# A change to a kernel

A Trainium2 kernel in raw Bass. Each change is traced through the code before it is run; then its result is given, and at the end why.

## The inputs

From the reference program:

~~~python
D_MODEL = 1024
BATCH = 1
SEQ = 1024
DEPTH = 1
RET_HEADS = 4
RET_DK = 128
RET_DV = 256
GLA_HEADS = 4
GLA_DK = 128
GLA_DV = 256
GLA_GATE_RANK = 16
GLA_GATE_NORMALIZER = 16.0
CHUNK = 128
N_BRANCHES = 2
N_EXPERTS = 16
EC_CAPACITY_FACTOR = 2
D_FF = 2816
ROPE_THETA = 10000.0
NORM_EPS = 1e-6
RET_QK = RET_HEADS * RET_DK
RET_V = RET_HEADS * RET_DV
GLA_QK = GLA_HEADS * GLA_DK
GLA_V = GLA_HEADS * GLA_DV
IN_SPLITS = (RET_QK, RET_QK, RET_V, RET_V,
             GLA_QK, GLA_QK, GLA_V, GLA_V, 2 * GLA_GATE_RANK,
             N_BRANCHES * D_MODEL)
D_IN = sum(IN_SPLITS)
kernel_name = 'hybrid_retention_gla_ec_moe_encoder'
_drawn_inputs = setup_inputs
def setup_inputs(seed: int = 0) -> dict:
    key = jax.random.key(seed)
    ks = jax.random.split(key, 24)
    L, D = DEPTH, D_MODEL
    f32 = jnp.float32
    def dense(k, shape, fan_in):
        return jax.random.normal(k, shape, f32) * fan_in ** -0.5
    def gain(k, shape):
        return 1.0 + 0.02 * jax.random.normal(k, shape, f32)
    gamma0 = 1.0 - 2.0 ** (-5.0 - np.arange(RET_HEADS))
    logit0 = jnp.asarray(np.log(gamma0) - np.log1p(-gamma0), f32)
    return {
        'x': jax.random.normal(ks[0], (BATCH, SEQ, D), f32),
        'positions': jnp.broadcast_to(jnp.arange(SEQ, dtype=jnp.int32), (BATCH, SEQ)),
        'norm_mix': gain(ks[1], (L, D)),
        'w_in': dense(ks[2], (L, D, D_IN), D),
        'ret_decay_fwd': logit0 + 0.05 * jax.random.normal(ks[3], (L, RET_HEADS), f32),
        'ret_decay_bwd': logit0 + 0.05 * jax.random.normal(ks[4], (L, RET_HEADS), f32),
        'ret_norm': gain(ks[5], (L, RET_V)),
        'gla_gate_w_fwd': dense(ks[6], (L, GLA_GATE_RANK, GLA_QK), GLA_GATE_RANK),
        'gla_gate_b_fwd': 0.1 * jax.random.normal(ks[7], (L, GLA_QK), f32),
        'gla_gate_w_bwd': dense(ks[8], (L, GLA_GATE_RANK, GLA_QK), GLA_GATE_RANK),
        'gla_gate_b_bwd': 0.1 * jax.random.normal(ks[9], (L, GLA_QK), f32),
        'gla_norm': gain(ks[10], (L, GLA_V)),
        'w_branch_ret': dense(ks[11], (L, RET_V, D), RET_V),
        'w_branch_gla': dense(ks[12], (L, GLA_V, D), GLA_V),
        'w_out': dense(ks[13], (L, D, D), D),
        'norm_ffn': gain(ks[14], (L, D)),
        'w_router': dense(ks[15], (L, D, N_EXPERTS), D),
        'w_gate': dense(ks[16], (L, N_EXPERTS, D, D_FF), D),
        'w_up': dense(ks[17], (L, N_EXPERTS, D, D_FF), D),
        'w_down': dense(ks[18], (L, N_EXPERTS, D_FF, D), D_FF),
        'norm_final': gain(ks[19], (D,)),
    }
def setup_inputs(seed=0):
    import zlib
    import numpy as np
    out = dict(_drawn_inputs(seed))
    spreads = {}
    factors = {'ret_norm': 5.868,
     'gla_gate_b_fwd': 4.179,
     'gla_gate_b_bwd': 4.279,
     'gla_norm': 6.069,
     'norm_ffn': 3.961,
     'norm_final': 2.833}
    for name, (base, spread) in spreads.items():
        noise = np.random.default_rng([zlib.crc32(name.encode()), seed]).standard_normal(out[name].shape)
        drawn = base * np.exp(spread * noise) if base else spread * noise
        out[name] = jnp.asarray(drawn.astype(out[name].dtype))
    for name, factor in factors.items():
        out[name] = (out[name] * factor).astype(out[name].dtype)
    return out
~~~

## The kernel

This version passes the check below. Parts that the changes do not touch are left out, as marked.

~~~python
import itertools
from contextlib import ExitStack
import numpy as np
import concourse.bass as bass
from concourse import mybir
ALU = mybir.AluOpType
ACT = mybir.ActivationFunctionType
F32 = mybir.dt.float32
F32R = mybir.dt.float32r
I32 = mybir.dt.int32
U32 = mybir.dt.uint32
AX_X = mybir.AxisListType.X
P = 128
SEQ = 1024
D = 1024
NT = SEQ // P
KC = D // P
HEADS = 4
DK = 128
DV = 256
RANK = 16
EXPERTS = 16
D_FF = 2816
CAPACITY = 2 * SEQ // EXPERTS
EPS = 1e-6
QK_SCALE = DK ** -0.5
# ... lines 27 to 34 left out
N_CONST = 904
# ... lines 36 to 53 left out
class Chain:
    def __init__(self, eng, sem):
        self.eng, self.sem, self.base, self.n = eng, sem, 0, 0
    def start(self, base=0):
        self.base, self.n = base, 0
    def mark(self, ins):
        self.n += 1
        ins.then_inc(self.sem, 1)
    def wait(self):
        self.eng.wait_ge(self.sem, self.base + self.n)
    def link(self, ins):
        self.mark(ins)
        self.wait()
def inverse_root(nc, chain, out, root, square, scratch):
    chain.link(nc.vector.reciprocal(out, root))
    chain.link(nc.vector.tensor_tensor(scratch, out, out, ALU.mult))
    chain.link(nc.vector.tensor_tensor(scratch, scratch, square, ALU.mult))
    chain.link(nc.vector.tensor_scalar(scratch, scratch, -0.5, 1.5, ALU.mult, ALU.add))
    chain.link(nc.vector.tensor_tensor(out, out, scratch, ALU.mult))
# ... lines 73 to 79 left out
def mixer(nc, sems, x_in, x, consts, norm_mix, w_in, decay, ret_norm, positions, gate_w, gate_b, gla_norm, w_branches,
          w_out, norm_ffn, w_router, cst, store, affinity, sums, x_mid, h_mid):
    HD, SLOTS, RAW = 2 * HEADS, 3, 2
# ... lines 83 to 155 left out
    with ExitStack() as ctx:
        sb = lambda n, s, d=F32: ctx.enter_context(nc.sbuf_tensor(f"m_{n}", s, d))
        sem = lambda n: sems.enter_context(nc.semaphore(f"m_{n}"))
# ... lines 159 to 173 left out
        stat = sb("stat", [P, 6, NT])
# ... lines 175 to 187 left out
        def at(n, base, first, shape, d=F32):
# ... lines 189 to 209 left out
        x_sb = at("x", area_at, 12288, [P, NT, D])
# ... lines 211 to 215 left out
        gain_row = at("gain_row", area_at, 18432, [P, D])
# ... lines 217 to 223 left out
        gain_in = sem("gain_in")
# ... lines 225 to 229 left out
        w_loaded = [sem(f"w_loaded{s}") for s in range(RAW)]
        w_high = sem("w_high")
        w_split = sem("w_split")
# ... lines 233 to 253 left out
        rooted = sem("rooted")
# ... lines 255 to 280 left out
        stored = [(x_stored, 16 * NT)] + [(s, 16 * (NT // 4)) for s in h_stored]
# ... lines 282 to 285 left out
        dve_chain = sem("dve_chain")
# ... lines 287 to 331 left out
        block = ctx.enter_context(nc.Block())
        @block.sync
        def _(sp):
            w = w_in[0].rearrange("(c p) n -> p c n", p=P)
            def load(n):
                kind, hd, i = blocks[n]
                b, h = hd // HEADS, hd % HEADS
                if n >= RAW:
                    sp.wait_ge(w_split, n - RAW + 1)
# ... lines 341 to 361 left out
                with nc.allow_non_contiguous_dma(reason="128-byte rows of the gate's low rank"):
                    sp.dma_start(dst, src).then_inc(w_loaded[n % RAW], 16)
            sp.dma_start(cst[:, 0:P], consts[:, 0:P]).then_inc(gain_in, 16)
            with nc.allow_non_contiguous_dma(reason="a column of gains"):
                sp.dma_start(mix_gain[:], norm_mix).then_inc(gain_in, 16)
            for t in range(NT):
                sp.dma_start(x_sb[:, t, :], x[0, t * P:(t + 1) * P, :]).then_inc(x_in[t], 16)
                if t in (2, 3):
                    load(t - 2)
            sp.dma_start(cst[:, P:N_CONST], consts[:, P:N_CONST]).then_inc(const_in, 16)
            sp.dma_start(pos_i[:], positions.to_broadcast([P, SEQ])).then_inc(table_in, 16)
            for k in range(2):
                sp.dma_start(lg[:, k, :], decay[k].to_broadcast([P, HEADS])).then_inc(table_in, 16)
            for b, gain in enumerate((ret_norm, gla_norm)):
                sp.dma_start(gains[b][:], gain).then_inc(small_in, 16)
            sp.dma_start(router[:], w_router[0].rearrange("(c p) n -> p c n", p=P)).then_inc(small_in, 16)
            with nc.allow_non_contiguous_dma(reason="a column of gains"):
                sp.dma_start(ffn_gain[:], norm_ffn[0].rearrange("(c p) -> p c", p=P)).then_inc(small_in, 16)
            for n in range(2, len(blocks)):
                load(n)
            for t in range(NT):
                sp.wait_ge(mid_taken, NT + t + 1)
                sp.dma_start(x_mid[t * P:(t + 1) * P, :], x_t[:, t, :]).then_inc(x_stored, 16)
                sp.wait_ge(h_normed, t + 1)
                sp.dma_start(h_mid[t * P:(t + 1) * P, :], h2[:, t % 4]).then_inc(h_stored[t % 4], 16)
        @block.gpsimd
        def _(pool):
            def add_sum(hd, u):
                n = 16 * hd + u
                j, half = 4 * (u // 8) + u % 4, (u % 8) // 4
                wait_proj_taken(pool, ("E", hd, u))
                dst = sums[hd // HEADS][j, :, half * HALF:(half + 1) * HALF]
                if hd % HEADS:
                    pool.wait_ge(summed[n % 4], 16 * ((n - 16) // 4 + 1))
                    pool.dma_start(dst, stage[:, n % 4], accum_op=ALU.add).then_inc(summed[n % 4], 16)
                else:
                    pool.dma_start(dst, stage[:, n % 4]).then_inc(summed[n % 4], 16)
            def wait_sums(hd):
                for s in range(4):
                    pool.wait_ge(summed[s], 16 * 4 * (hd + 1))
            pool.wait_ge(act_tables, 2)
            pool.wait_ge(ones_set, 1)
            for k in range(2):
                pool.dma_start(gate_all[k][RANK * k:RANK * (k + 1), :], gate_w[k][0]).then_inc(gate_in, 16)
                pool.dma_start(gate_all[k][2 * RANK:2 * RANK + 1, :], gate_b[k]).then_inc(gate_in, 16)
            for hd in range(HD - 1):
                for u in range(16):
                    add_sum(hd, u)
            wait_sums(HEADS - 1)
            for j in range(KC):
                if j == 0:
                    pool.wait_ge(keys_weighted, 2 * HEADS)
                if j == 4:
                    wait_work(pool, ("K", HD - 1, 3))
                if j == 6:
                    pool.wait_ge(out_done, NT * HD)
                pool.dma_start(merged[:, j, :], sums[0][j]).then_inc(r_in[j], 16)
            for u in range(16):
                add_sum(HD - 1, u)
            wait_sums(HD - 1)
            wait_proj(pool, ("E", HD - 1, 15))
            for u in range(16):
                if u >= 4:
                    pool.wait_ge(m_split, u - 3)
                j, half = u // 2, u % 2
                pool.dma_start(gla_sum[:, u % 4], sums[1][j, :, half * HALF:(half + 1) * HALF]
                               ).then_inc(g_in[u % 4], 16)
                if u == 3:
                    pool.dma_start(gain_row[:], norm_ffn.to_broadcast([P, D])).then_inc(row_in, 16)
            wait_proj(pool, ("G", 0, 15))
            for t in range(NT):
                pool.dma_start(x_t[:, t, :], x[0, t * P:(t + 1) * P, :]).then_inc(res_in[t], 16)
        @block.scalar
        def _(act):
            chain = Chain(act, act_chain)
            split = itertools.count()
            def split_high():
                n = next(split)
                s, width = slot_of[n], block_width(n)
                act.wait_ge(w_loaded[n % RAW], 16 * (n // RAW + 1))
                wait_slot_free(act, n)
                nc.scalar.activation(w_part[s][0][:, 0:width], w_raw[n % RAW][:, 0:width], ACT.Copy).then_inc(w_high, 1)
            def square(t):
                act.wait_ge(x_in[t], 16)
# ... lines 446 to 449 left out
            def root(g):
                act.wait_ge(x_meaned, g + 1)
                at = slice(*GROUPS[g])
                nc.scalar.activation(stat[:, 1, at], stat[:, 3, at], ACT.Sqrt).then_inc(x_rooted, 1)
# ... lines 454 to 460 left out
            def take_first_qk(i):
# ... lines 462 to 464 left out
                scale, h0 = 1.0 if w else QK_SCALE, DK // 2
# ... lines 466 to 470 left out
            def take_qk(hd, i):
# ... lines 472 to 474 left out
                scale = 1.0 if w else QK_SCALE
# ... lines 476 to 507 left out
            def high_of_flip(hd, i):
# ... lines 509 to 511 left out
                nc.scalar.activation(oT[0][:, i // 2, at], lit_sb[:, n % 4], ACT.Copy).then_inc(o_high, 1)
            def take_keys(hd):
                for i in range(2):
# ... lines 515 to 517 left out
                    for k in range(2):
                        ins = nc.scalar.activation(kw[:, 4 * i:4 * i + 4, k, :], src, ACT.Copy,
                                                   scale=cols[:, hd, k:k + 1])
                    work_took(ins, u)
            def read_gate(hd, i):
# ... lines 523 to 527 left out
                if i == 3:
                    chain.mark(ins)
                    act.wait_ge(act_chain, chain.base + chain.n)
                    act.sem_inc(z_read, 1)
                else:
                    ins.then_inc(z_read, 1)
            def exp_near(hd, k, of_keys):
# ... lines 535 to 539 left out
                else:
                    nc.scalar.activation(kd[:, k, :], tmp[:, k, :], ACT.Exp, scale=-1.0).then_inc(exp_done, 1)
# ... lines 542 to 592 left out
            for h in range(HEADS):
                for k in range(2):
                    ins = nc.scalar.activation(rows[:, h, k, :], cst[:, C_ROW + k * P:C_ROW + (k + 1) * P], ACT.Exp,
                                               scale=lt[:, 3, k, h:h + 1])
# ... lines 597 to 599 left out
            for hd in range(HD):
# ... lines 601 to 649 left out
                nc.scalar.activation(small[:, 1, :], small[:, 0, :], ACT.Sqrt).then_inc(rooted, 1)
# ... lines 651 to 668 left out
            def high_of_merged(i):
                act.wait_ge(gated, i + 1)
                at = slice((i % 2) * HALF, (i % 2) * HALF + HALF)
                nc.scalar.activation(mT[0][:, i // 2, at], gla_sum[:, i % 4], ACT.Copy).then_inc(m_high, 1)
# ... lines 673 to 679 left out
            def square_mid(t, c):
# ... lines 681 to 683 left out
                nc.scalar.activation(lit_sb[:, 0], x_t[:, t, c * HALF:(c + 1) * HALF], ACT.Square,
                                     accum_out=stat[:, c, t:t + 1]).then_inc(mid_squared, 1)
# ... lines 686 to 691 left out
            def root_mid(g):
                act.wait_ge(mid_meaned, g + 1)
                at = slice(*MID_GROUPS[g])
                nc.scalar.activation(stat[:, 2, at], stat[:, 3, at], ACT.Sqrt).then_inc(mid_rooted, 1)
# ... lines 696 to 723 left out
        def _(dve):
            chain = Chain(dve, dve_chain)
            split = itertools.count()
            def split_low():
# ... lines 728 to 730 left out
                nc.vector.tensor_tensor(w_part[s][1][:, 0:width], w_raw[n % RAW][:, 0:width],
                                        w_part[s][0][:, 0:width], ALU.subtract).then_inc(w_split, 1)
# ... lines 733 to 749 left out
            def rope_first(w):
# ... lines 751 to 756 left out
                nc.vector.tensor_tensor(dst, dst, other, ALU.add).then_inc(roped, 2)
            def rope(hd, i):
# ... lines 759 to 767 left out
                nc.vector.tensor_tensor(dst, dst, swapped_sb[:, i, :], ALU.add).then_inc(roped, 1)
# ... lines 769 to 844 left out
            def weigh_rows(hd):
# ... lines 846 to 848 left out
                for k in range(2):
                    ins = nc.vector.tensor_tensor(qw[:, k, :].rearrange("p (n i) -> p n i", i=P),
# ... lines 851 to 853 left out
            def head_stats(hd):
# ... lines 855 to 863 left out
                if is_ret(hd):
                    nc.vector.tensor_scalar(small[:, 0, :], mv[:, :, 1], EPS, None, ALU.add).then_inc(squares_done, 1)
# ... lines 866 to 870 left out
            def head_norm(hd):
                dve.wait_ge(rooted, hd + 1)
# ... lines 873 to 904 left out
            def gate_gla(i):
# ... lines 906 to 913 left out
                nc.vector.tensor_tensor(gla_sum[:, i % 4], gla_sum[:, i % 4], merged[at], ALU.add).then_inc(gated, 1)
# ... lines 915 to 941 left out
            def decay_rates():
# ... lines 943 to 945 left out
                for h in range(HEADS):
                    chain.link(nc.vector.tensor_scalar(dists[:, h, :], cst[:, C_AHEAD:C_AHEAD + P], lt[:, 3, 0, h:h + 1],
                                                       None, ALU.mult))
                    ins = nc.vector.scalar_tensor_tensor(out=dists[:, h, :], in0=cst[:, C_BEHIND:C_BEHIND + P],
# ... lines 950 to 953 left out
            dve.wait_ge(gain_in, 32)
# ... lines 955 to 1066 left out
            for u in TAIL:
                if u[0] == "R":
                    gate_ret(u[2])
                for _ in range(REFILL.get(u, 0)):
# ... lines 1071 to 1078 left out
            def take_mid(q, i):
                t, c = (4 * q + i, 0) if q < 2 else (i, 1)
                at = (slice(None), t, slice(c * HALF, (c + 1) * HALF))
# ... lines 1082 to 1085 left out
                nc.vector.tensor_tensor(x_t[at], src, x_t[at], ALU.add).then_inc(mid_taken, 1)
            def root_of(g):
                first, end = MID_GROUPS[g]
                at = slice(first, end)
                dve.wait_ge(mid_squared, NT + end)
                chain.link(nc.vector.tensor_tensor(stat[:, 3, at], stat[:, 0, at], stat[:, 1, at], ALU.add))
                nc.vector.tensor_scalar(stat[:, 3, at], stat[:, 3, at], 1.0 / D, EPS, ALU.mult, ALU.add
                                        ).then_inc(mid_meaned, 1)
                dve.wait_ge(mid_rooted, g + 1)
                inverse_root(nc, chain, stat[:, 4, at], stat[:, 2, at], stat[:, 3, at], stat[:, 5, at])
            def norm_mid(t):
                if t >= 4:
                    dve.wait_ge(h_stored[t % 4], 16 * (t // 4))
                nc.vector.scalar_tensor_tensor(out=h2[:, t % 4], in0=x_t[:, t, :], scalar=stat[:, 4, t:t + 1],
                                               in1=gain_row[:], op0=ALU.mult, op1=ALU.mult).then_inc(h_normed, 1)
            for _ in range(3):
# ... lines 1102 to 1104 left out
            for _ in range(4):
# ... lines 1106 to 1108 left out
            for _ in range(2):
                split_low()
            wait_work(dve, ("Z", HD - 1, 3))
            nc.vector.memset(affinity, 0.0).then_inc(affinity_cleared, 1)
# ... lines 1113 to 1121 left out
            wide = lambda a: a.unsqueeze(2).to_broadcast([P, NT, EXPERTS])
            dve.wait_ge(routed, NT)
            src = proj[0][:, 0:NT * EXPERTS].rearrange("p (t e) -> p t e", e=EXPERTS)
            chain.link(nc.vector.tensor_tensor(logit[:], src, wide(stat[:, 4, :]), ALU.mult))
            chain.link(nc.vector.tensor_reduce(peak[:, 0, :], logit[:], AX_X, ALU.max))
            nc.vector.tensor_tensor(logit[:], logit[:], wide(peak[:, 0, :]), ALU.subtract).then_inc(shifted, 1)
            dve.wait_ge(exped, 1)
            chain.link(nc.vector.tensor_reduce(peak[:, 1, :], logit[:], AX_X, ALU.add))
            chain.link(nc.vector.reciprocal(peak[:, 2, :], peak[:, 1, :]))
            nc.vector.tensor_tensor(logit[:], logit[:], wide(peak[:, 2, :]), ALU.mult).then_inc(softmaxed, 1)
            norm_mid(NT - 1)
        @block.tensor
        def _(pe):
            def part(b):
                pe.wait_ge(w_split, nth_block[b] + 1)
# ... lines 1137 to 1147 left out
            def turn_x(t):
                pe.wait_ge(x_normed, t + 1)
                for half in range(2):
                    dst = begin_work(("N", 0, 2 * t + half))
                    for c in range(4):
                        kc = 4 * half + c
                        last = nc.tensor.transpose(dst[:, c * P:(c + 1) * P], x_sb[:, t, kc * P:(kc + 1) * P], ident)
# ... lines 1155 to 1216 left out
            def score(hd, i):
                dst = begin_work(("Q", hd, i))
                if is_ret(hd):
                    pe.wait_ge(roped, 4 * hd + 4)
                    for n in range(4):
                        c = slice((4 * i + n) * P, (4 * i + n + 1) * P)
                        last = nc.tensor.matmul(dst[:, n * P:(n + 1) * P], kd[:, 0, c], qd[:, 0, c],
                                                start=True, stop=True)
                else:
                    for n in range(2):
                        for k in range(2):
                            c = slice((2 * i + n) * P, (2 * i + n + 1) * P)
# ... lines 1229 to 1241 left out
            def outputs(hd):
# ... lines 1243 to 1247 left out
                for n in range(NT):
                    c = slice(n * P, (n + 1) * P)
# ... lines 1250 to 1275 left out
            pe.wait_ge(gain_in, 32)
# ... lines 1277 to 1369 left out
            def route(t, c):
# ... lines 1371 to 1375 left out
                for kc in range(4 * c, 4 * c + 4):
                    last = nc.tensor.matmul(proj[0][:, t * EXPERTS:(t + 1) * EXPERTS],
# ... lines 1378 to 1398 left out
            turn_mid(NT - 1, 1)
            route(NT - 1, 1)
            pe.wait_ge(softmaxed, 1)
            for b in range(2):
                dst = begin_work(("T", 0, b))
                for c in range(4):
# ... lines 1405 to 1411 stand in the diff
    BLOCKS = [w // P for w in WIDE]
    RAW, PARTS, AHEAD = 9, 4, 3
    SLOT = 2 * D
    def pieces(kind, i):
        if kind != "down":
            return [(kind, i, 2 * n, 2) for n in range(KC // 2)]
        at, found = 0, []
# ... lines 1419 to 1426 left out
    UNITS = len(order)
    assert UNITS % RAW == 0 and UNITS % PARTS == 0
    begins, ends = {}, {}
    for k, (kind, i, _, _) in enumerate(order):
        begins.setdefault((kind, i), k)
        ends[kind, i] = k
    TURN_AT = {ends["up", i] + 3: i for i in range(TILES)}
    GROUPS = 2
    ROUNDS = CAPACITY // 8
    def size(k):
        kind, i, _, n = order[k]
        return n * (D if kind == "down" else WIDE[i])
    def group_blocks(i, g):
        return min(4, BLOCKS[i] - 4 * g)
    with ExitStack() as ctx:
        sb = lambda n, s, d=F32: ctx.enter_context(nc.sbuf_tensor(f"e_{n}", s, d))
        sem = lambda n: sems.enter_context(nc.semaphore(f"e_{n}"))
        psum = lambda n, s: ctx.enter_context(nc.psum_tensor(f"e_{n}", s, F32))
        raw = [sb(f"raw{s}", [P, SLOT]) for s in range(RAW)]
        part = [[sb(f"part{s}{k}", [P, SLOT], F32R) for k in range(2)] for s in range(PARTS)]
        xg = sb("xg", [P, D])
        xgT = [sb(f"xgT{k}", [P, KC, P], F32R) for k in range(2)]
        silu = sb("silu", [P, D])
        act_sb = sb("act", [P, D])
        actT = [[sb(f"actT{s}{k}", [P, KC, P], F32R) for k in range(2)] for s in range(2)]
        y_sb = sb("y", [P, D])
        ROWS, SECOND = 32 + EXPERTS, 32
        left = [silu[0:ROWS, 0:SEQ // 2], act_sb[0:ROWS, 0:SEQ // 2]]
        top = sb("top", [ROWS, CAPACITY])
        top_at = sb("top_at", [ROWS, CAPACITY], U32)
        pair = sb("pair", [ROWS, 2, CAPACITY])
        first_wins = sb("first_wins", [P, EXPERTS], U32)
        token_f = sb("token_f", [P, EXPERTS])
        weight = sb("weight", [P, EXPERTS])
        token = sb("token", [P, EXPERTS], U32)
# ... lines 1462 to 1473 stand in the diff
        unit_done = sem("unit_done")
        silu_done = sem("silu_done")
        act_done = sem("act_done")
        act_turned = sem("act_turned")
        act_high = sem("act_high")
        act_split = sem("act_split")
        gathered = sem("gathered")
        x_turned = sem("x_turned")
# ... lines 1482 to 1484 left out
        scattered = sem("scattered")
        y_free = sem("y_free")
        chosen = sem("chosen")
        lists_turned = sem("lists_turned")
        lists_taken = sem("lists_taken")
        indices_next = sem("indices_next")
# ... lines 1491 to 1496 stand in the diff
            with eng.Fori(0, EXPERTS - 1) as e:
                body(e, False)
            body(EXPERTS - 1, True)
        def bank(tile, i):
            return tile[:, :, 0:WIDE[i] // 2]
        def columns(tile, i):
            return tile[:, 0:WIDE[i]].rearrange("p (b n) -> p b n", b=2)
        @block.sync
        def _(sp):
            def load(e, k):
                kind, i, c, n = order[k]
                if kind == "down":
                    f0 = FIRST[i] + c * P
                    src = w_down[0].rearrange("e f n -> (e f) n")[bass.ds(e * D_FF + f0, n * P), :
                                                                  ].rearrange("(j p) n -> p j n", p=P)
                else:
                    w = w_gate if kind == "gate" else w_up
                    src = w[0][bass.ds(e, 1), c * P:(c + n) * P, FIRST[i]:FIRST[i] + WIDE[i]
                               ].rearrange("e (c p) n -> p (e c) n", p=P)
                dst = raw[k % RAW][:, 0:size(k)].rearrange("p (c n) -> p c n", c=n)
                sp.dma_start(dst, src).then_inc(raw_in[k % RAW], 16)
            for s, n in mid_stored:
                sp.wait_ge(s, n)
            for k in range(RAW):
                load(0, k)
            def body(e, last):
# ... lines 1523 to 1529 stand in the diff
            def carry_wait(at):
                nc.gpsimd.tensor_tensor(pool_idle[:, at:at + 1], cst[:, C_EPS:C_EPS + 1], cst[:, C_EPS:C_EPS + 1],
                                        ALU.add).then_inc(carried, 1)
            def gather():
                pool.indirect_dma_start(xg[:], None, h_mid, bass.IndirectOffsetOnAxis(ap=token_next[:, 0:1], axis=0)
                                        ).then_inc(gathered, 16)
            for s, n in mid_stored:
                pool.wait_ge(s, n)
# ... lines 1538 to 1557 stand in the diff
            act.sem_inc(silu_done, 1)
            def split_high(e, k):
                n = UNITS * e + k
                act.wait_ge(raw_in[k % RAW], 16 * (UNITS // RAW) * e + 16 * (k // RAW + 1))
                act.wait_ge(unit_done, n + 1)
                nc.scalar.activation(part[k % PARTS][0][:, 0:size(k)], raw[k % RAW][:, 0:size(k)], ACT.Copy
                                     ).then_inc(w_high, 1)
            def x_part(e, u):
                act.wait_ge(x_turned, 2 * e + u + 1)
                nc.scalar.activation(xgT[0][:, 4 * u:4 * u + 4, :], turn[u][:], ACT.Copy).then_inc(x_high, 1)
            for k in range(AHEAD):
# ... lines 1569 to 1574 stand in the diff
                        if p == ends["gate", i] + 1:
# ... lines 1576 to 1581 stand in the diff
                                act.wait_ge(act_turned, GROUPS * (TILES * e + i) + g + 1)
                                nc.scalar.activation(actT[i % 2][0][:, 4 * g:4 * g + n, :], turn[g][:, 0:n, :],
                                                     ACT.Copy).then_inc(act_high, 1)
                    if p == begins["down", TILES - 1] + 1 and not last:
                        for u in range(2):
                            x_part(e + 1, u)
                    k = p + AHEAD
                    if k < UNITS:
# ... lines 1590 to 1601 stand in the diff
            dve.sem_inc(act_done, 1)
            def split_low(e, k):
                dve.wait_ge(w_high, UNITS * e + k + 1)
                nc.vector.tensor_tensor(part[k % PARTS][1][:, 0:size(k)], raw[k % RAW][:, 0:size(k)],
                                        part[k % PARTS][0][:, 0:size(k)], ALU.subtract).then_inc(w_split, 1)
            def x_part(e, u):
                dve.wait_ge(x_high, 2 * e + u + 1)
                nc.vector.tensor_tensor(xgT[1][:, 4 * u:4 * u + 4, :], turn[u][:], xgT[0][:, 4 * u:4 * u + 4, :],
                                        ALU.subtract).then_inc(x_split, 1)
            now = affinity
            for r in range(ROUNDS):
                eight = slice(8 * r, 8 * r + 8)
                chain.link(nc.vector.max(top[:, eight], now[:]))
                chain.mark(nc.vector.max_index(top_at[:, eight], top[:, eight], now[:]))
                if r < ROUNDS - 1:
                    chain.link(nc.vector.match_replace(left[r % 2], top[:, eight], now[:], -1.0))
# ... lines 1618 to 1624 left out
            high, low = turn[0][:, 0, 0:EXPERTS], turn[0][:, 0, SECOND:ROWS]
            chain.mark(nc.vector.tensor_scalar(token_f[:], turn[0][:, 1, SECOND:ROWS], float(SEQ // 2), None, ALU.add))
            chain.link(nc.vector.tensor_copy(weight[:], low))
            chain.link(nc.vector.tensor_tensor(first_wins[:], high, weight[:], ALU.is_ge))
            chain.link(nc.vector.copy_predicated(token_f[:], first_wins[:], turn[0][:, 1, 0:EXPERTS]))
            nc.vector.tensor_copy(token[:], token_f[:]).then_inc(lists_taken, 1)
            dve.wait_ge(lists_taken, 1)
            nc.vector.tensor_copy(token_next[:], token[:, 0:1]).then_inc(indices_next, 1)
            nc.vector.tensor_tensor(weight[:], weight[:], high, ALU.max).then_inc(lists_taken, 1)
# ... lines 1634 to 1637 left out
            def body(e, last):
                for p in range(UNITS):
                    for i in range(TILES):
                        if p == ends["up", i] + 1:
                            dve.wait_ge(unit_done, PARTS + UNITS * e + p)
                            dve.wait_ge(silu_done, 1 + TILES * e + i + 1)
                            nc.vector.tensor_tensor(columns(act_sb, i), columns(silu, i), bank(up_ps, i), ALU.mult
                                                    ).then_inc(act_done, 1)
                        if p == ends["up", i] + 4:
                            for g in range(GROUPS):
                                n = group_blocks(i, g)
                                dve.wait_ge(act_high, GROUPS * (TILES * e + i) + g + 1)
                                nc.vector.tensor_tensor(actT[i % 2][1][:, 4 * g:4 * g + n, :], turn[g][:, 0:n, :],
                                                        actT[i % 2][0][:, 4 * g:4 * g + n, :], ALU.subtract
                                                        ).then_inc(act_split, 1)
                    if p == begins["down", TILES - 1] + 1 and not last:
                        for u in range(2):
                            x_part(e + 1, u)
                    k = p + AHEAD
                    if k < UNITS:
# ... lines 1658 to 1673 stand in the diff
            pe.wait_ge(chosen, 1)
            for of in range(2):
                last = nc.tensor.transpose(turn[0][:, of, 0:ROWS], pair[:, of, :], ident[0:ROWS, 0:ROWS])
            last.then_inc(lists_turned, 1)
            def turn_x(e):
                pe.wait_ge(gathered, 16 * e + 16)
                for u in range(2):
                    for c in range(4):
                        kc = 4 * u + c
                        last = nc.tensor.transpose(turn[u][:, c, :], xg[:, kc * P:(kc + 1) * P], ident)
                    last.then_inc(x_turned, 1)
            pe.wait_ge(lists_taken, 2)
            turn_x(0)
            def turn_act(e, i):
                pe.wait_ge(act_done, 1 + TILES * e + i + 1)
                if i == 0:
                    pe.wait_ge(x_split, 2 * e + 2)
                else:
                    pe.wait_ge(act_split, GROUPS * (TILES * e + i))
# ... lines 1693 to 1697 left out
            def body(e, last):
                for k, (kind, i, c0, n) in enumerate(order):
                    if k in TURN_AT:
                        turn_act(e, TURN_AT[k])
                    if k == begins["down", TILES - 1] and not last:
                        pe.wait_ge(act_split, GROUPS * (TILES * e + TILES))
                        turn_x(e + 1)
                    w = part[k % PARTS]
                    pe.wait_ge(w_split, UNITS * e + k + 1)
                    if kind == "down":
                        if k == begins[kind, i]:
                            pe.wait_ge(act_split, GROUPS * (TILES * e + i + 1))
                            if i == 0:
                                pe.wait_ge(y_taken, e + 1)
                        for j in range(n):
                            c = c0 + j
                            for xi, wi in ((0, 0), (0, 1), (1, 0)):
                                for half in range(2):
                                    ins = nc.tensor.matmul(
                                        y_ps[:, half, :], actT[i % 2][xi][:, c, :],
                                        w[wi][:, j * D + 512 * half:j * D + 512 * half + 512],
                                        start=(i, c, xi, wi) == (0, 0, 0, 0),
                                        stop=(i, c, xi, wi) == (TILES - 1, BLOCKS[TILES - 1] - 1, 1, 0))
                    else:
                        wide, half_wide = WIDE[i], WIDE[i] // 2
                        dst = gate_ps if kind == "gate" else up_ps
                        if k == begins[kind, i]:
                            if kind == "gate":
                                if i == 0:
                                    pe.wait_ge(x_split, 2 * e + 2)
                                pe.wait_ge(silu_done, 1 + TILES * e + i)
                            else:
                                pe.wait_ge(act_done, 1 + TILES * e + i)
                        for j in range(n):
                            kc = c0 + j
                            for xi, wi in ((0, 0), (0, 1), (1, 0)):
                                for half in range(2):
                                    ins = nc.tensor.matmul(
                                        dst[:, half, 0:half_wide], xgT[xi][:, kc, :],
                                        w[wi][:, j * wide + half * half_wide:j * wide + (half + 1) * half_wide],
                                        start=(kc, xi, wi) == (0, 0, 0),
# ... lines 1739 to 1791 stand in the diff
    dram = lambda n, s: nc.dram_tensor(n, s, F32, kind="Internal").ap()
    sums = (dram("ret_sum", (KC, P, SEQ)), dram("gla_sum", (KC, P, SEQ)))
    x_mid, h_mid = dram("x_mid", (SEQ, D)), dram("h_mid", (SEQ, D))
    with ExitStack() as sems, nc.sbuf_tensor("cst", [P, N_CONST], F32) as cst, \
            nc.sbuf_tensor("store", [P, SEQ], F32) as store:
        x_in = [sems.enter_context(nc.semaphore(f"x_in{t}")) for t in range(NT)]
        affinity = store[0:32 + EXPERTS, 0:SEQ // 2]
# ... lines 1799 to 1806 stand in the diff
def kernel(**inputs):
    import concourse.bacc as _bacc
    from concourse.bass_utils import run_bass_kernel_spmd as _run
    nc = _bacc.Bacc("TRN2", target_bir_lowering=False, num_devices=1)
    arrays, args = {}, []
    for name in _INS:
        a = make_constants() if name == "consts" else np.asarray(inputs[name])
# ... lines 1814 to 1818 left out
    out = nc.dram_tensor("out_dram", (1, SEQ, D), F32, kind="ExternalOutput").ap()
# ... lines 1820 to 1822 left out
~~~

## The check

Each version is built for the chip and then run in the instruction-level simulator with its race detector on. The run must end, and the outputs must be finite and agree with the reference within bounds. A version can fail by a data race, a semaphore race, a deadlock, NaN or inf, wrong values, a read of memory that it has not written, or a refusal by the build. The simulator fills memory that was never written with NaN and refuses most reads of bytes that still belong to an earlier tile.

## Change 1, to the kernel above

~~~diff
--- before.py
+++ after.py
@@ -1405,7 +1405,7 @@
                     last = nc.tensor.transpose(dst[0:EXPERTS, c * P:(c + 1) * P], logit[:, 4 * b + c, :], ident)
                 last.then_inc(work_done, 1)
     return stored
-def experts(nc, sems, mid_stored, affinity, cst, x_mid, h_mid, w_gate, w_up, w_down):
+def experts(nc, sems, mid_stored, affinity, store, cst, x_mid, h_mid, w_gate, w_up, w_down, norm_final, out):
     WIDE = (1024, 1024, 768)
     FIRST = (0, 1024, 2048)
     TILES = len(WIDE)
@@ -1462,12 +1462,23 @@
         weight_now = sb("weight_now", [P, 1])
         token_now = sb("token_now", [P, 1], U32)
         token_next = sb("token_next", [P, 1], U32)
+        stat = sb("stat", [P, 5, NT])
+        own_stat = sb("own_stat", [P, 6])
+        pass_sb = sb("pass", [P, D])
         idle = sb("idle", [P, 2])
         pool_idle = sb("pool_idle", [P, 2])
         gate_ps = psum("gate_ps", [P, 2, 512])
         up_ps = psum("up_ps", [P, 2, 512])
         y_ps = psum("y_ps", [P, 2, 512])
         turn = [psum(f"turn{b}", [P, 4, P]) for b in range(2)]
+        LAST = EXPERTS - 1
+        X_RAW = [(UNITS - RAW + m) % RAW for m in range(NT // 2)]
+        gain_row = y_sb
+        passing = [store, pass_sb]
+        PASS_AT, SQUARE_AT = 8, 12
+        FIRST_HALF = NT // 2
+        def x_tile(t):
+            return raw[X_RAW[t // 2]][:, (t % 2) * D:(t % 2) * D + D]
         raw_in = [sem(f"raw_in{s}") for s in range(RAW)]
         w_high = sem("w_high")
         w_split = sem("w_split")
@@ -1491,6 +1502,23 @@
         indices_now = sem("indices_now")
         dve_chain = sem("dve_chain")
         carried = sem("carried")
+        x_in = [sem(f"x_in{m}") for m in range(NT // 2)]
+        gain_in = sem("gain_in")
+        squared = sem("squared")
+        meaned = sem("meaned")
+        rooted = sem("rooted")
+        root_ready = sem("root_ready")
+        passed_in = [sem(f"passed_in{b}") for b in range(2)]
+        gained = sem("gained")
+        scaled = sem("scaled")
+        dve_normed = sem("dve_normed")
+        out_stored = sem("out_stored")
+        own_added = sem("own_added")
+        own_squared = sem("own_squared")
+        own_meaned = sem("own_meaned")
+        own_rooted = sem("own_rooted")
+        own_normed = sem("own_normed")
+        own_placed = sem("own_placed")
         ident = cst[:, C_IDENT:C_IDENT + P]
         block = ctx.enter_context(nc.Block())
         def loop(eng, body):
@@ -1523,7 +1551,29 @@
                 for k in range(UNITS - RAW if last else UNITS):
                     sp.wait_ge(w_split, UNITS * e + k + 1)
                     load(e + (k + RAW) // UNITS, (k + RAW) % UNITS)
+                    t = (k - PASS_AT) // 2
+                    if last and 0 <= t < NT and k == PASS_AT + 2 * t:
+                        if t == 0:
+                            sp.wait_ge(scattered, 16 * LAST)
+                        if t > 1:
+                            sp.wait_ge(squared, t - 1)
+                        sp.dma_start(passing[t % 2][:], x_mid[t * P:(t + 1) * P, :]).then_inc(passed_in[t % 2], 16)
+                if last:
+                    sp.wait_ge(squared, NT)
+                    sp.dma_start(gain_row[:], norm_final.unsqueeze(0).to_broadcast([P, D])).then_inc(gain_in, 16)
+                    for m in range(NT // 2):
+                        sp.wait_ge(w_split, UNITS * LAST + UNITS - RAW + m + 1)
+                        sp.dma_start(raw[X_RAW[m]][:].rearrange("p (c n) -> p c n", c=2),
+                                     x_mid[2 * m * P:2 * (m + 1) * P, :].rearrange("(c p) n -> p c n", p=P)
+                                     ).then_inc(x_in[m], 16)
             loop(sp, body)
+            for t in range(NT):
+                if t < FIRST_HALF:
+                    sp.wait_ge(scaled, t + 1)
+                else:
+                    sp.wait_ge(dve_normed, t - FIRST_HALF + 1)
+                sp.dma_start(out[0, t * P:(t + 1) * P, :], x_tile(t)).then_inc(out_stored, 16)
+            sp.wait_ge(out_stored, 16 * NT)
         @block.gpsimd
         def _(pool):
             pool.sem_inc(y_free, 1)
@@ -1538,20 +1588,33 @@
             pool.wait_ge(indices_next, 1)
             gather()
             def body(e, last):
-                if not last:
-                    pool.wait_ge(indices_next, e + 2)
-                    pool.wait_ge(x_turned, 2 * e + 2)
-                    carry_wait(0)
-                    gather()
+                if last:
+                    pool.wait_ge(x_turned, 2 * EXPERTS)
+                    pool.indirect_dma_start(xg[:], None, x_mid, bass.IndirectOffsetOnAxis(ap=token_next[:, 0:1], axis=0)
+                                            ).then_inc(gathered, 16)
+                    return
+                pool.wait_ge(indices_next, e + 2)
+                pool.wait_ge(x_turned, 2 * e + 2)
+                carry_wait(0)
+                gather()
                 pool.wait_ge(indices_now, e + 1)
                 pool.wait_ge(y_taken, e + 2)
-                pool.wait_ge(carried, 2 * e + (0 if last else 1))
+                pool.wait_ge(carried, 2 * e + 1)
                 carry_wait(1)
                 pool.indirect_dma_start(x_mid, bass.IndirectOffsetOnAxis(ap=token_now[:, 0:1], axis=0), y_sb[:], None,
                                         compute_op=ALU.add).then_inc(scattered, 16)
                 pool.wait_ge(scattered, 16 * e + 16)
                 pool.sem_inc(y_free, 1)
             loop(pool, body)
+            pool.wait_ge(gain_in, 16)
+            for t in range(FIRST_HALF):
+                pool.wait_ge(x_in[t // 2], 16)
+                nc.gpsimd.tensor_tensor(x_tile(t), x_tile(t), gain_row[:], ALU.mult).then_inc(gained, 1)
+            pool.wait_ge(out_stored, 16 * NT)
+            pool.wait_ge(own_normed, 1)
+            pool.indirect_dma_start(out[0], bass.IndirectOffsetOnAxis(ap=token_next[:, 0:1], axis=0), xg[:], None
+                                    ).then_inc(own_placed, 16)
+            pool.wait_ge(own_placed, 16)
         @block.scalar
         def _(act):
             act.sem_inc(y_taken, 1)
@@ -1569,6 +1632,17 @@
                 split_high(0, k)
             for u in range(2):
                 x_part(0, u)
+            def square_rows(t):
+                act.wait_ge(passed_in[t % 2], 16 * (t // 2 + 1))
+                if t:
+                    act.wait_ge(squared, t)
+                nc.scalar.activation(y_sb[:], passing[t % 2][:], ACT.Square, accum_out=stat[:, 0, t:t + 1]
+                                     ).then_inc(squared, 1)
+            def scale_rows(t):
+                if t == 0:
+                    act.wait_ge(root_ready, 1)
+                act.wait_ge(gained, t + 1)
+                nc.scalar.activation(x_tile(t), x_tile(t), ACT.Copy, scale=stat[:, 2, t:t + 1]).then_inc(scaled, 1)
             def body(e, last):
                 for p in range(UNITS):
                     for i in range(TILES):
@@ -1576,6 +1650,9 @@
                             act.wait_ge(unit_done, PARTS + UNITS * e + p)
                             act.wait_ge(act_done, TILES * e + i + 1)
                             nc.scalar.activation(columns(silu, i), bank(gate_ps, i), ACT.Silu).then_inc(silu_done, 1)
+                            if last and i == TILES - 1:
+                                act.wait_ge(meaned, 1)
+                                nc.scalar.activation(stat[:, 1, :], stat[:, 3, :], ACT.Sqrt).then_inc(rooted, 1)
                         if p == ends["up", i] + 4:
                             for g in range(GROUPS):
                                 n = group_blocks(i, g)
@@ -1590,12 +1667,27 @@
                         split_high(e, k)
                     elif not last:
                         split_high(e + 1, k - UNITS)
+                    t = (k - SQUARE_AT) // 2
+                    if last and 0 <= t < NT and k == SQUARE_AT + 2 * t:
+                        square_rows(t)
+                    if last and k in (UNITS - 2, UNITS - 1):
+                        for t in range(2):
+                            scale_rows(2 * (k - UNITS + 2) + t)
+                if last:
+                    return
                 act.wait_ge(unit_done, PARTS + UNITS * e + UNITS)
                 act.wait_ge(y_free, e + 1)
                 act.wait_ge(indices_now, e + 1)
                 nc.scalar.activation(y_sb[:].rearrange("p (h n) -> p h n", h=2), y_ps[:], ACT.Copy,
                                      scale=weight_now[:, 0:1]).then_inc(y_taken, 1)
             loop(act, body)
+            for half in range(2):
+                act.wait_ge(own_added, half + 1)
+                at = slice(half * 512, half * 512 + 512)
+                nc.scalar.activation(silu[:, at], xg[:, at], ACT.Square, accum_out=own_stat[:, half:half + 1]
+                                     ).then_inc(own_squared, 1)
+            act.wait_ge(own_meaned, 1)
+            nc.scalar.activation(own_stat[:, 3:4], own_stat[:, 2:3], ACT.Sqrt).then_inc(own_rooted, 1)
         @block.vector
         def _(dve):
             chain = Chain(dve, dve_chain)
@@ -1658,16 +1750,44 @@
                         split_low(e, k)
                     elif not last:
                         split_low(e + 1, k - UNITS)
+                    if last and k == SQUARE_AT + 2 * NT - 2:
+                        dve.wait_ge(squared, NT)
+                        nc.vector.tensor_scalar(stat[:, 3, :], stat[:, 0, :], 1.0 / D, EPS, ALU.mult, ALU.add
+                                                ).then_inc(meaned, 1)
+                    if last and k == UNITS - 3:
+                        dve.wait_ge(rooted, 1)
+                        inverse_root(nc, chain, stat[:, 2, :], stat[:, 1, :], stat[:, 3, :], stat[:, 4, :])
+                        dve.sem_inc(root_ready, 1)
                     if p == 6:
+                        if last:
+                            continue
                         dve.wait_ge(y_free, e + 1)
-                        if not last:
-                            nc.vector.memset(idle[:, 0:1], 0.0)
-                            nc.vector.tensor_copy(token_next[:], token[:, bass.ds(e + 1, 1)]).then_inc(indices_next, 1)
-                            dve.wait_ge(indices_next, e + 2)
+                        nc.vector.memset(idle[:, 0:1], 0.0)
+                        nc.vector.tensor_copy(token_next[:], token[:, bass.ds(e + 1, 1)]).then_inc(indices_next, 1)
+                        dve.wait_ge(indices_next, e + 2)
                         nc.vector.memset(idle[:, 1:2], 0.0)
                         nc.vector.tensor_copy(weight_now[:], weight[:, bass.ds(e, 1)])
                         nc.vector.tensor_copy(token_now[:], token[:, bass.ds(e, 1)]).then_inc(indices_now, 1)
             loop(dve, body)
+            dve.wait_ge(gain_in, 16)
+            for t in range(FIRST_HALF, NT):
+                dve.wait_ge(x_in[t // 2], 16)
+                nc.vector.scalar_tensor_tensor(out=x_tile(t), in0=x_tile(t), scalar=stat[:, 2, t:t + 1], in1=gain_row[:],
+                                               op0=ALU.mult, op1=ALU.mult).then_inc(dve_normed, 1)
+            dve.wait_ge(gathered, 16 * EXPERTS + 16)
+            dve.wait_ge(unit_done, PARTS + UNITS * EXPERTS)
+            for half in range(2):
+                at = slice(half * 512, half * 512 + 512)
+                nc.vector.scalar_tensor_tensor(out=xg[:, at], in0=y_ps[:, half, :], scalar=weight[:, LAST:LAST + 1],
+                                               in1=xg[:, at], op0=ALU.mult, op1=ALU.add).then_inc(own_added, 1)
+            dve.wait_ge(own_squared, 2)
+            chain.link(nc.vector.tensor_scalar(own_stat[:, 2:3], own_stat[:, 0:1], own_stat[:, 1:2], 1.0 / D,
+                                               ALU.add, ALU.mult))
+            nc.vector.tensor_scalar(own_stat[:, 2:3], own_stat[:, 2:3], EPS, None, ALU.add).then_inc(own_meaned, 1)
+            dve.wait_ge(own_rooted, 1)
+            inverse_root(nc, chain, own_stat[:, 4:5], own_stat[:, 3:4], own_stat[:, 2:3], own_stat[:, 0:1])
+            nc.vector.scalar_tensor_tensor(out=xg[:], in0=xg[:], scalar=own_stat[:, 4:5], in1=gain_row[:],
+                                           op0=ALU.mult, op1=ALU.mult).then_inc(own_normed, 1)
         @block.tensor
         def _(pe):
             pe.sem_inc(unit_done, PARTS)
@@ -1739,53 +1859,6 @@
                                         stop=(kc, xi, wi) == (KC - 1, 1, 0))
                     ins.then_inc(unit_done, 1)
             loop(pe, body)
-def normalize_output(nc, sems, x_in, x_mid, norm_final, cst, out):
-    with ExitStack() as ctx:
-        sb = lambda n, s, d=F32: ctx.enter_context(nc.sbuf_tensor(f"f_{n}", s, d))
-        sem = lambda n: sems.enter_context(nc.semaphore(f"f_{n}"))
-        x_sb = sb("x", [P, NT, D])
-        y_sb = sb("y", [P, NT, D])
-        gain_row = sb("gain_row", [P, D])
-        stat = sb("stat", [P, 5, NT])
-        gain_in = sem("gain_in")
-        squared = sem("squared")
-        meaned = sem("meaned")
-        rooted = sem("rooted")
-        normed = sem("normed")
-        dve_chain = sem("dve_chain")
-        stored = sem("stored")
-        with nc.Block() as block:
-            @block.sync
-            def _(sp):
-                for t in range(NT):
-                    sp.dma_start(x_sb[:, t, :], x_mid[t * P:(t + 1) * P, :]).then_inc(x_in[t], 16)
-                    if t == 0:
-                        sp.dma_start(gain_row[:], norm_final.unsqueeze(0).to_broadcast([P, D])).then_inc(gain_in, 16)
-                for t in range(NT):
-                    sp.wait_ge(normed, t + 1)
-                    sp.dma_start(out[0, t * P:(t + 1) * P, :], y_sb[:, t, :]).then_inc(stored, 16)
-                sp.wait_ge(stored, 16 * NT)
-            @block.scalar
-            def _(act):
-                for t in range(NT):
-                    act.wait_ge(x_in[t], 32)
-                    nc.scalar.activation(y_sb[:, t, :], x_sb[:, t, :], ACT.Square,
-                                         accum_out=stat[:, 0, t:t + 1]).then_inc(squared, 1)
-                    act.wait_ge(meaned, t + 1)
-                    nc.scalar.activation(stat[:, 1, t:t + 1], stat[:, 3, t:t + 1], ACT.Sqrt).then_inc(rooted, 1)
-            @block.vector
-            def _(dve):
-                chain = Chain(dve, dve_chain)
-                dve.wait_ge(gain_in, 16)
-                for t in range(NT):
-                    dve.wait_ge(squared, t + 1)
-                    nc.vector.tensor_scalar(stat[:, 3, t:t + 1], stat[:, 0, t:t + 1], 1.0 / D, EPS,
-                                            ALU.mult, ALU.add).then_inc(meaned, 1)
-                    dve.wait_ge(rooted, t + 1)
-                    inverse_root(nc, chain, stat[:, 2, t:t + 1], stat[:, 1, t:t + 1],
-                                 stat[:, 3, t:t + 1], stat[:, 4, t:t + 1])
-                    nc.vector.scalar_tensor_tensor(out=y_sb[:, t, :], in0=x_sb[:, t, :], scalar=stat[:, 2, t:t + 1],
-                                                   in1=gain_row[:], op0=ALU.mult, op1=ALU.mult).then_inc(normed, 1)
 def build_encoder(nc, x, positions, consts, norm_mix, w_in, decay_fwd, decay_bwd, ret_norm, gate_w_fwd, gate_b_fwd,
                   gate_w_bwd, gate_b_bwd, gla_norm, w_branch_ret, w_branch_gla, w_out, norm_ffn, w_router,
                   w_gate, w_up, w_down, norm_final, out):
@@ -1799,8 +1872,7 @@
         stored = mixer(nc, sems, x_in, x, consts, norm_mix, w_in, (decay_fwd, decay_bwd), ret_norm, positions,
                        (gate_w_fwd, gate_w_bwd), (gate_b_fwd, gate_b_bwd), gla_norm, (w_branch_ret, w_branch_gla),
                        w_out, norm_ffn, w_router, cst, store, affinity, sums, x_mid, h_mid)
-        experts(nc, sems, stored, affinity, cst, x_mid, h_mid, w_gate, w_up, w_down)
-        normalize_output(nc, sems, x_in, x_mid, norm_final, cst, out)
+        experts(nc, sems, stored, affinity, store, cst, x_mid, h_mid, w_gate, w_up, w_down, norm_final, out)
 _INS = ["x", "positions", "consts", "norm_mix", "w_in", "ret_decay_fwd", "ret_decay_bwd", "ret_norm", "gla_gate_w_fwd",
         "gla_gate_b_fwd", "gla_gate_w_bwd", "gla_gate_b_bwd", "gla_norm", "w_branch_ret", "w_branch_gla", "w_out",
         "norm_ffn", "w_router", "w_gate", "w_up", "w_down", "norm_final"]
~~~

### Trace

1. The hunks, in order.
- `experts` gains `store`, `norm_final`, `out`.
- New SBUF: `stat` [P,5,8], `own_stat` [P,6], `pass_sb` [P,1024]. Aliases: `gain_row = y_sb`, `passing = [store, pass_sb]`, `x_tile(t)` in `raw`.
- 21 new semaphores (`x_in`, `squared`, `gained`, `own_*` and so on).
- SP, last expert: streams `x_mid` through `passing`, loads the gain into `y_sb`, reloads `x_mid` into `raw`, then stores `out`.
- Pool: the last body only gathers `x_mid` rows into `xg`; afterwards it multiplies tiles 0-3 by the gain and scatters `xg` into `out`.
- ACT: squares, one Sqrt, scaling of tiles 0-3; no last y copy; own-row squares and root.
- DVE: mean, inverse root, tiles 4-7, own rows.
- `normalize_output` and its call go.

2. Constants. Gate and up give 3 × 8 = 24 units. Down covers 22 blocks of at most two each, so at least 11; the asserts on 9 and 4 then give `UNITS` = 36 as the natural value. `X_RAW` = (27+m) % 9 = 0,1,2,3. The order list itself is left out.

3. Does the `raw` reload overwrite live weights? Slot m is last used by unit 27+m. SP waits `w_split` >= 540+27+m+1, so for m=0 568. That increment is the subtract that reads `raw[0]`, and it waited on `w_high` from ACT's read. SP issues no weight load after k=26 (unit 35, slot 8). Closed by that wait.

4. Streaming. k=8,10,...,22 gives t=0..7. At t=0 SP waits `scattered` 240, fifteen scatters, so all earlier experts are in `x_mid`. t=2 waits `squared` 1 and reuses `store` after square 0; t=7 waits 6, so square 5 has read `pass_sb`. The semaphores `passed_in[b]` reach 16,32,48,64, and the DMA for t=2 is issued only after square 0, which itself waited for 16, so two in-flight DMAs never share one count. The Trainium skill's DMA page warns of exactly that sharing; this guard meets it.

5. `store` also holds `affinity`. Its reads are round 0 of the DVE selection, followed by linked waits, and the first new write is behind `w_split` of expert 15, from much later DVE work. No overlap.

6. Is `y_sb` free as scratch for the squares? Its last reader is scatter 14. ACT's square 0 waits `passed_in[0]`, whose DMA follows SP's `scattered` wait. Later squares wait `squared` t, ordering writes to `y_sb`. The gain DMA follows `squared` 8. ACT's `if last: return` removes the final y copy that would have overwritten the gain. Closed.

7. Can SP wait on ACT in a circle? SP at k=12 needs `squared` 1, made by ACT at k=12 (p=9) after `split_high(12)`; unit 12 was loaded at SP k=3. At SP k=22, `squared` 6 comes from t=5 at ACT k=22; unit 22 was loaded at k=13. ACT's t=7 at k=26 needs the DMA from SP k=22. No cycle. Scatter 14 needs `y_taken` 16 and `indices_now` 15, both from body 14.

8. DVE at k=26 (p=23) waits `squared` 8, made by ACT at p=23, then increments `meaned`. ACT waits `meaned` at p = `ends["gate", 2] + 1`. Would that come before p=23? If it did, ACT would wait for its own later square. The order lines are left out. With all gate/up pairs first, turn 2 would fall at unit 26 inside down 0, while `actT[0]` is rewritten with only `act_turned` waited; that order would be unsafe in passing code. With down 0 between up 1 and gate 2, gate 2 is units 20-23 and the wait falls at p=24, one step after p=23. That is consistent with the constants; another order, with gate 2 ahead of down 0, is not excluded by the printed lines. Residual risk only.

9. The root. DVE at k=33 (p=30) waits `rooted`, from ACT at about p=24. `inverse_root` writes `stat[:,2,:]` with links, the last of which waits, and then `root_ready` rises. ACT at k=34 (p=31) waits `root_ready` and `gained`. Pool needs `gain_in` and `x_in[0]`, which need units 27 and 28 split, DVE p=24 and 25. No cycle at p=31 or p=32. `stat[:,3,:]` is read by DVE after ACT, which had waited `meaned`.

10. Tiles 0-3: Pool multiplies in place, elementwise in SBUF, so no core reads another core's partitions; ACT waits `gained` t+1, SP waits `scaled` t+1. ACT Copy with a pointer scale is the form already used with `weight_now`. Tiles 4-7: DVE waits `x_in[2]`, `x_in[3]`, SP waits `dve_normed` 1..4. Each reads its own half of a 2048-element slot. All eight stores sum to 128.

11. Pool, last body. `x_turned` increments twice in each of 16 turns, giving 32, so `xg` has been read for expert 15. Gathers 0..15 give `gathered` 256, and PE's turn required it, so the new one alone makes 272, which DVE waits for. `token_next` holds expert 15's list: the last copy is in body 14 with `e + 1` = 15, and the last DVE body skips it by `continue`. That `continue` stands in the final statement of the loop, so it skips nothing outside that `if`. `x_mid` is stable since Pool itself waited `scattered` 240. No `carry_wait` precedes this gather; the first gather also follows a bare wait, and `wait_ge` on the queue orders the issue.

12. Own rows. DVE waits `unit_done` 4+576 = 580, all of PE's units, then reads `y_ps[:, half, :]` as the only PSUM tensor input and `weight[:, 15]`. ACT squares half 0 while DVE writes half 1: disjoint columns of `xg`. `silu` is scratch after DVE's last product, and DVE order plus `own_added` covers it. Sum, 1/D, then EPS are linked; Sqrt goes to column 3; `inverse_root` uses column 0 as scratch after it was consumed. The final product on `xg` follows `own_squared` 2. The arithmetic matches y·weight + x, normalised.

13. The scatter into `out[0]`: Pool waits `out_stored` 128 and `own_normed`, so old rows are replaced afterwards. One expert's 128 tokens come from a selection that removes each chosen value, and the skill's unique-index condition for scatters holds. Rows outside the list have no expert 15 contribution, so their streaming norm is final.

14. Space: raw 72, part 64, xg 4, xgT 8, silu, act, y 12, actT 16, pass 4, store 4, cst under 4, small lists about 3: about 191 KiB of 208. New tensors follow the early-written lists, so those keep their place. The PSUM tensors are unchanged. Semaphores rise by 21 minus 9 removed; the total cannot be formed.

15. Weighing. The riskiest access is `y_sb` serving as scatter source, square scratch and gain row; `scattered` 240 and `squared` 8 close it. The only open place is ACT's `meaned` wait against the unseen order, where the evidence favours p=24. The forecast is a pass.

Verdict before the run: it passes the check (chance of passing: 83 in 100).

### Result

The version passed the check. It also gave the right result on a Trainium2 chip.

## Why change 1 passed

A near version failed with a data race:

~~~text
RaceCondition: Single-core race (core 0)
WRITE(e_y) without proper synchronization with prior op WRITE(e_y) that updates e_gain_in to 16, but this WRITE only waited on e_gain_in >= 0. The prior op is SDMA packets on HWDGE queue of SP (qSPDynamicHW) engines 0,1,2,3,4,5,6,7,8,9,10,11,12,13,14,15 (#711 on engine 0).
Prior Instruction I-11395 :  SP DMACopy out=[dt.float32@e_y_set:[[1024, 128], [1, 1024]]] in=[dt.float32@in_norm_final_dram_set:[[0, 128], [1, 1024]]] queue=qSPDynamicHW mode=Copy oob_is_err=True cce_op=AluOpType.bypass single_packet=False ant_dge_precooked=True  update:S[e_gain_in]+=16
[cut]
~~~

From that version to this one:

~~~diff
--- before.py
+++ after.py
@@ -1560,4 +1560,5 @@
                         sp.dma_start(passing[t % 2][:], x_mid[t * P:(t + 1) * P, :]).then_inc(passed_in[t % 2], 16)
                 if last:
+                    sp.wait_ge(squared, NT)
                     sp.dma_start(gain_row[:], norm_final.unsqueeze(0).to_broadcast([P, D])).then_inc(gain_in, 16)
                     for m in range(NT // 2):
@@ -1750,5 +1751,5 @@
                     elif not last:
                         split_low(e + 1, k - UNITS)
-                    if last and k == SQUARE_AT + 2 * NT:
+                    if last and k == SQUARE_AT + 2 * NT - 2:
                         dve.wait_ge(squared, NT)
                         nc.vector.tensor_scalar(stat[:, 3, :], stat[:, 0, :], 1.0 / D, EPS, ALU.mult, ALU.add
~~~

The easiest place to break is `y_sb`, which has three uses: source of the scatters of the first fifteen experts, and in the last expert scratch output of `square_rows` and, as `gain_row = y_sb`, the destination of the `norm_final` DMA. ACT writes `y_sb` in all eight squares; SP then writes it by DMA. What orders the two is `sp.wait_ge(squared, NT)` just before `sp.dma_start(gain_row[:], ...)`.

Without that line SP's latest wait on `squared` is `sp.wait_ge(squared, t - 1)` at t=7, a value of 6, which does not count squares 6 and 7. Its last `w_split` wait before the DMA, 567, reaches only ACT's `split_high` at k=26, which ACT issues before square 7, so square 7 at least may still write `y_sb`. The near version lacked the wait. Its message names two writes of `e_y`; the prior one is the `norm_final` DMA updating `e_gain_in` to 16, and the later one had waited only on `e_gain_in >= 0`. The later instruction is cut off; of the printed writers of `y_sb`, only ACT's last square can still be pending at that point.

The earlier end is held by `sp.wait_ge(scattered, 16 * LAST)`, 240, before the first streamed tile; readers of the gain wait `gain_in` 16. The rule, that a DMA's write and another engine's write to the same bytes need a semaphore order, fits the message; the Trainium skill likewise says engines synchronise only through semaphores.

The other differing line moves DVE's mean from k=28 to k=26. The message does not bear on it.

The trace in hindsight. The forecast was right. Step 6 decided it: "the gain DMA follows `squared` 8" is the guard the near version lacked, and step 15 named it.

Step 10's "All eight stores sum to 128" holds: 8 × 16 = 128. Step 7's counts also recount: SP k=22 waits `squared` 6, and square 5 runs at ACT k=22.

Step 11's "the first gather also follows a bare wait" is true of the printed code; the order of the last gather after the last reads of `xg` comes from `pool.wait_ge(x_turned, 2 * EXPERTS)`, 32.

Step 14 is false in "21 minus 9 removed": `normalize_output` made seven semaphores (`gain_in`, `squared`, `meaned`, `rooted`, `normed`, `dve_chain`, `stored`), and the outer `x_in` list stays, so the count rises by 14. Step 9 is inexact in tying `gain_in` and `x_in[0]` to units 27 and 28: `gain_in` needs unit 26 split, `x_in[0]` unit 27, and unit 28 is for `x_in[1]`. Neither slip changes the forecast.

Steps 2 and 8 rested on the left-out order list (36 units, gate 2 at 20 to 23). The pass settles step 8's doubt of a circle through `meaned`, without printing the order.

To carry over. When a buffer is reused as scratch and then as a DMA destination, check that the DMA's issuing queue waits for the last scratch write, not only for the count its earlier buffer rotation needed.
